# A change to a kernel

A Trainium2 kernel in Tile for eight cores. Each change is traced through the code before it is run; then its result is given, and at the end why.

## The inputs

From the reference program:

~~~python
D_MODEL = 2048
BATCH = 1
SEQ = 512
DEPTH = 1
D_MIX = D_MODEL
D_FOURIER = D_MIX // 2
N_FOURIER_GROUPS = 4
FOURIER_GROUP = D_FOURIER // N_FOURIER_GROUPS
D_MLSTM = D_MIX - D_FOURIER
N_MLSTM_HEADS = 4
HEAD_V = D_MLSTM // N_MLSTM_HEADS
HEAD_QK = HEAD_V // 2
D_QK = N_MLSTM_HEADS * HEAD_QK
N_GATES = 4 * N_MLSTM_HEADS
D_IN = D_FOURIER + 2 * D_QK + 2 * D_MLSTM + N_GATES
CHUNK = 64
D_FF = 5632
CONV_W = 3
N_MOD = 6
EPS = 1e-6
M_INIT = -1e30
kernel_name = "hybrid_fnet_mlstm_convffn_adaln_block"
_drawn_inputs = setup_float32
def setup_float32(seed: int = 0) -> dict:
    key = jax.random.key(0)
    ks = jax.random.split(key, 20)
    f32 = jnp.float32
    H = N_MLSTM_HEADS
    x = jax.random.normal(ks[0], (BATCH, SEQ, D_MODEL), f32)
    c = jax.random.normal(ks[1], (BATCH, D_MODEL), f32)
    w_ada = jax.random.normal(ks[2], (D_MODEL, N_MOD * D_MODEL), f32) * (0.5 * D_MODEL ** -0.5)
    b_ada = 0.02 * jax.random.normal(ks[3], (N_MOD * D_MODEL,), f32)
    norm1_w = 1.0 + 0.02 * jax.random.normal(ks[4], (D_MODEL,), f32)
    w_in = jax.random.normal(ks[5], (D_MODEL, D_IN), f32) * (D_MODEL ** -0.5)
    bi_f = -1.0 + 0.1 * jax.random.normal(ks[6], (H,), f32)
    bf_f = jnp.linspace(3.0, 6.0, H, dtype=f32) + 0.1 * jax.random.normal(ks[7], (H,), f32)
    bi_b = -1.0 + 0.1 * jax.random.normal(ks[8], (H,), f32)
    bf_b = jnp.linspace(3.0, 6.0, H, dtype=f32) + 0.1 * jax.random.normal(ks[9], (H,), f32)
    b_gates = jnp.concatenate([bi_f, bf_f, bi_b, bf_b])
    mlstm_norm_w = 1.0 + 0.02 * jax.random.normal(ks[10], (D_MLSTM,), f32)
    w_out = jax.random.normal(ks[11], (D_MIX, D_MODEL), f32) * (D_MIX ** -0.5)
    norm2_w = 1.0 + 0.02 * jax.random.normal(ks[12], (D_MODEL,), f32)
    w_up = jax.random.normal(ks[13], (D_MODEL, 2 * D_FF), f32) * (D_MODEL ** -0.5)
    w_conv = jax.random.normal(ks[14], (CONV_W, 2 * D_FF), f32) * (CONV_W ** -0.5)
    b_conv = 0.02 * jax.random.normal(ks[15], (2 * D_FF,), f32)
    w_down = jax.random.normal(ks[16], (D_FF, D_MODEL), f32) * (D_FF ** -0.5)
    norm_f_w = 1.0 + 0.02 * jax.random.normal(ks[17], (D_MODEL,), f32)
    return {"x": x, "c": c, "w_ada": w_ada, "b_ada": b_ada, "norm1_w": norm1_w,
            "w_in": w_in, "b_gates": b_gates, "mlstm_norm_w": mlstm_norm_w, "w_out": w_out,
            "norm2_w": norm2_w, "w_up": w_up, "w_conv": w_conv, "b_conv": b_conv,
            "w_down": w_down, "norm_f_w": norm_f_w}
def setup_float32(seed=0):
    import zlib
    import numpy as np
    out = dict(_drawn_inputs(seed))
    spreads = {}
    factors = {'norm1_w': 8.0, 'mlstm_norm_w': 27.951, 'norm2_w': 8.0, 'b_conv': 8.0, 'norm_f_w': 8.182}
    for name, (base, spread) in spreads.items():
        noise = np.random.default_rng([zlib.crc32(name.encode()), seed]).standard_normal(out[name].shape)
        drawn = base * np.exp(spread * noise) if base else spread * noise
        out[name] = __import__('jax').numpy.asarray(drawn.astype(out[name].dtype))
    for name, factor in factors.items():
        out[name] = (out[name] * factor).astype(out[name].dtype)
    return out
def setup_inputs():
    return {k: jnp.asarray(v).astype(jnp.bfloat16) for k, v in setup_float32(0).items()}
~~~

## The kernel

This version passes the check below. Parts that the changes do not touch are left out, as marked.

~~~python
import ml_dtypes
import numpy as np
import concourse.bass as bass
from concourse import mybir
BF = mybir.dt.bfloat16
F32 = mybir.dt.float32
ALU = mybir.AluOpType
ACT = mybir.ActivationFunctionType
GROUPS = [list(range(8))]
AXES = ("core_a", "core_b", "hbm")
EPS = 1e-6
P = 128
SEQ = 512
FF = 704
NCH = 11
# ... lines 16 to 38 left out
def kernel(tc, ins, outs):
# ... lines 40 to 44 left out
    def allgather(dst, src, pat):
        with tc.collective(replica_groups=GROUPS, shared_outs=[dst], sems=1) as cc:
            (recv,) = cc.sems
            inc = cc.remote_dma_broadcast_einops(dst, src, remote_sem=recv, repeat=pat)
            cc.wait_inc(recv, inc, acquire=[dst])
# ... lines 50 to 71 left out
    def alltoall(dst, src, pat="R P S F -> S P R F"):
        with tc.collective(replica_groups=GROUPS, shared_outs=[dst], sems=1) as cc:
            (recv,) = cc.sems
            inc = cc.remote_dma_broadcast_einops(dst, src, remote_sem=recv, rearrange=pat)
            cc.wait_inc(recv, inc, acquire=[dst])
# ... lines 77 to 83 left out
    ):
        pid = nc.sync.partition_id()
        pida = nc.scalar.partition_id()
        pidv = nc.vector.partition_id()
        pidg = nc.gpsimd.partition_id()
        identb = kp.tile([P, 128], BF, name="identb")
        cst = kp.tile([P, 4, 512], BF, name="cst")
        cgsg = kp.tile([P, 2, 2, 256], BF, name="cgsg")
        ftab = kp.tile([P, 5, 128], F32, name="ftab")
        identf, tri_le, tri_ge = ftab[:, 0, :], ftab[:, 1, :], ftab[:, 2, :]
        ones_f = kp.tile([P, 128], F32, name="ones_f")
        ones_b = kp.tile([P, 128], BF, name="ones_b")
# ... lines 96 to 106 left out
        modv = kp.tile([P, 12], F32, name="modv")
        sc = kp.tile([P, 16, 2], BF, name="sc")
        scf = kp.tile([P, 16], F32, name="scf")
        wout = kp.tile([P, 16, 256], BF, name="wout")
        wcs = kp.tile([P, 8, 2, 256], BF, name="wcs")
        wup = kp.tile([P, 16, 1472], BF, name="wup")
        xq = kp.tile([P, 2, 8, 260], F32, name="xq")
        xo = kp.tile([P, 4, 256], BF, name="xo")
        xoT = kp.tile([P, 2, 512], BF, name="xoT")
# ... lines 116 to 132 left out
        ):
            ada_tiles = {}
            ada_src = ins["w_ada"].rearrange("(k p) c -> p k c", p=128)
            def load_ada(i, n=4, pool=None, after=None):
                t = (pool or wap).tile([P, 16, 256], BF, name="wada")
                s = 16 // n
                for q in range(n):
                    load(
                        t[:, s * q : s * q + s, :],
                        ada_src[:, s * q : s * q + s, bass.ds(pid * 256 + i * 2048, 256)],
                        after=after if q == 0 else None,
                    )
                ada_tiles[i] = t
            def calc_ada(i):
                t = ada_tiles[i]
                ps = psm.tile([P, 2, 2], F32, name="sm")
                for h in range(2):
                    for k in range(16):
                        nc.tensor.matmul(
                            ps[:, h, :],
                            lhsT=(t[k // 8][:, k % 8] if i == 5 else t[:, k])[:, h * 128 : h * 128 + 128],
                            rhs=sc[:, k, :],
                            start=(k == 0),
                            stop=(k == 15),
                        )
                mo = modv[:, 2 * i : 2 * i + 2]
                nc.vector.tensor_add(mo, ps[:, :, 0], vec1[:, 16 + 2 * i : 18 + 2 * i])
                nc.vector.tensor_add(mo, mo, ps[:, :, 1])
            wg = p1.tile([P, 16, 16], BF, name="wg")
            wqk = p1.tile([P, 16, 128], BF, name="wqk")
            wuvo = p1.tile([P, 16, 384], BF, name="wuvo")
            xT = p1.tile([P, 16, 512], BF, name="xT")
            pb = p1.tile([P, 4, 384], BF, name="pb")
# ... lines 166 to 191 left out
            for q in range(4):
                src = ins["b_conv"] if q == 0 else ins["w_conv"][q - 1]
                r0 = q * NCH
# ... lines 195 to 205 left out
            def load_up(c0, c1, after=None):
                for q in range(4):
                    for v in range(2):
                        load(
                            wup[:, 4 * q : 4 * q + 4, 768 * v + c0 : 768 * v + c1],
                            upsrc[:, 4 * q : 4 * q + 4, bass.ds(pid * FF + v * 5632 + c0, c1 - c0)],
                            after=after if q == 0 and v == 0 else None,
                        )
            tps = ptp.tile([P, 64], BF, name="tp")
# ... lines 215 to 221 left out
            g1 = p1.tile([P, 16], F32, name="g1")
            shl = p1.tile([P, 16, 2], BF, name="shl")
            wgf = p1.tile([P, 16, 16], F32, name="wgf")
            wg2 = p1.tile([P, 16, 32], BF, name="wg2")
            def x_tile(i):
                xt = xts[i]
                nc.scalar.activation(junk, xt[:], ACT.Square, accum_out=rx[:, i : i + 1])
                for hf in range(2):
                    tp = ptp.tile([P, 8, 128], BF, name="tp")
                    for k in range(8):
                        kk = hf * 8 + k
                        nc.tensor.transpose(tp[:, k, :], xt[:, kk * 128 : kk * 128 + 128], identb[:])
                    nc.vector.tensor_copy(xT[:, hf * 8 : hf * 8 + 8, i * 128 : i * 128 + 128], tp[:])
            x_tile(0)
            x_tile(1)
            wrm = kp.tile([P, 1], F32, name="wrm")
            nc.scalar.activation(wrm[:], eps_t[:], ACT.Sqrt)
            calc_ada(0)
            calc_ada(1)
            load_ada(2)
            load_ada(3)
            load_wout()
            mg = kp.tile([P, 8, 4], F32, name="mg")
            allgather(mg[:], modv[:, 0:4], "R p f -> S p R f")
            for i in range(4):
                nc.gpsimd.tensor_copy(xo[:, i, :], xts[i][:, bass.ds(pidg * 256, 256)])
            x_tile(2)
            nc.vector.scalar_tensor_tensor(
                out=g1[:].rearrange("p (r h) -> p r h", h=2),
                in0=mg[:, :, 2:4],
                scalar=1.0,
                in1=vec1[:, 28:44].rearrange("p (r h) -> p r h", h=2),
                op0=ALU.add,
                op1=ALU.mult,
            )
            shv = shl[:].rearrange("p (r h) e -> p r h e", h=2)
# ... lines 258 to 263 stand in the diff
            qkh = p1.tile([P, 16, 128], BF, name="qkh")
            qkl = p1.tile([P, 16, 128], BF, name="qkl")
            def split(k0, k1):
                for k in range(k0, k1):
                    nc.scalar.mul(qkh[:, k, :], wqk[:, k, :], g1[:, k : k + 1])
# ... lines 269 to 274 stand in the diff
            split(4, 8)
            rxd = pm_.tile([P, 4, 128], F32, name="nmd", bufs=2)
            for i in range(4):
# ... lines 278 to 288 stand in the diff
            gall = p1.tile([P, 4, 16], F32, name="gall")
            hdv = pidv // 2
            gsel = pm_.tile([P, 4, 4], F32, name="gsel")
            gI = [gsel[:, :, 0], gsel[:, :, 2]]
            fg = pm_.tile([P, 2, 4], F32, name="fg")
            lf = pm_.tile([P, 2, 4], F32, name="lf")
            ea = pm_.tile([P, 2, 4], F32, name="ea")
            def gates():
                pgs = psm.tile([P, 16], F32, name="sm")
                for e in range(2):
                    for k in range(16):
                        nc.tensor.matmul(
                            pgs[:],
                            lhsT=shl[:, k, e : e + 1].to_broadcast([P, 128]),
                            rhs=wg[:, k, :],
# ... lines 304 to 306 left out
                nc.vector.tensor_tensor(out=gsh[:], in0=pgs[:], in1=bg[:], op=ALU.add)
                pg = psm.tile([P, 4, 32], F32, name="sm")
                for i in range(4):
                    for k in range(16):
                        nc.tensor.matmul(
                            pg[:, i, :], lhsT=xT[:, k, i * 128 : i * 128 + 128], rhs=wg2[:, k, :], start=(k == 0), stop=(k == 15)
# ... lines 313 to 325 left out
            psw = None
            def shift_half(q):
                for m in range(3):
                    for k in range(8 * q, 8 * q + 8):
                        nc.tensor.matmul(
                            psw[:, q, m, :],
                            lhsT=wuvo[:, k, m * 128 : m * 128 + 128],
                            rhs=shl[:, k, :],
                            start=(k % 8 == 0),
                            stop=(k % 8 == 7),
                        )
# ... lines 337 to 348 left out
            def forget_sums():
                nc.vector.scalar_tensor_tensor(
                    out=lf[:], in0=fg[:], scalar=0.0, in1=ea[:], op0=ALU.min, op1=ALU.subtract
                )
                for d in range(2):
                    rev = slice(None) if d == 0 else slice(None, None, -1)
                    nc.vector.tensor_tensor_scan(
                        out=ex[:, d, rev],
                        data0=lf[:, d, rev],
                        data1=zer[:],
                        initial=0.0,
                        op0=ALU.add,
                        op1=ALU.add,
                    )
                nc.vector.tensor_tensor(out=ex[:], in0=ex[:], in1=lf[:], op=ALU.subtract)
                pf = psm.tile([P, 2, 4], F32, name="sm")
                for d, tri in enumerate((tri_le, tri_ge)):
                    nc.tensor.matmul(pf[:, d, :], lhsT=tri, rhs=lf[:, d, :], start=True, stop=False)
                    nc.tensor.matmul(pf[:, d, :], lhsT=ones_f[:], rhs=ex[:, d, :], start=False, stop=True)
                nc.vector.tensor_copy(Fc[:], pf[:])
                for d in range(2):
                    nc.vector.tensor_tensor(out=av[:, d, :], in0=gI[d], in1=Fc[:, d, :], op=ALU.subtract)
            def scan_rows(d):
                pr = ptp.tile([1, 512], F32, name="tp")
                for i in range(4):
                    nc.tensor.transpose(pr[0:1, i * 128 : i * 128 + 128], av[:, d, i : i + 1], identf)
                arow = pm_.tile([1, 512], F32, name="arow")
                nc.scalar.copy(arow[:], pr[:])
                rev = slice(None) if d == 0 else slice(None, None, -1)
                nc.vector.tensor_tensor_scan(
                    out=mrow[d][:, rev],
                    data0=arow[:, rev],
                    data1=arow[:, rev],
                    initial=-1e30,
                    op0=ALU.max,
                    op1=ALU.max,
                )
            def row_max(d):
                nmb = ptp.tile([P, 512], F32, name="tp")
                nc.tensor.matmul(nmb[:], lhsT=nones[:], rhs=mrow[d][:], start=True, stop=True)
                nmd = pm_.tile([P, 4, 128], F32, name="nmd", bufs=2)
                nmb4 = nmb[:].rearrange("p (i c) -> p i c", i=4)
                nc.vector.tensor_tensor(
                    out=nmd[:], in0=nmb4, in1=ftab[:, 3 + d, :].unsqueeze(1).to_broadcast([P, 4, 128]), op=ALU.add
# ... lines 393 to 399 left out
                    )
                return nmb4
            def guard(d, nmb4):
                mdg = pm_.tile([P, 4, 128], F32, name="nmd", bufs=2)
                nc.vector.tensor_tensor(out=mdg[:], in0=nmb4, in1=identf.unsqueeze(1).to_broadcast([P, 4, 128]), op=ALU.mult)
# ... lines 405 to 455 stand in the diff
                    out=qhl[:, 1, cs_], in0=qf[:, cs_], scalar=sw[:, 0:1], in1=qhl[:, 0, cs_], op0=ALU.add, op1=ALU.subtract
# ... lines 457 to 475 stand in the diff
                    nc.tensor.matmul(
# ... lines 477 to 488 stand in the diff
                    for m in range(3):
                        nc.tensor.matmul(pbr[:, m * 128 : m * 128 + 128], lhsT=ones_b[:], rhs=dgbs[m][:], start=True, stop=True)
                    nc.scalar.copy(brow[:], pbr[:])
                nc.vector.scalar_tensor_tensor(
                    out=pb[:, i, :], in0=pa[:], scalar=rx[:, i : i + 1], in1=brow[:], op0=ALU.mult, op1=ALU.add
                )
                if i == 1:
# ... lines 496 to 524 stand in the diff
                        st[:], lhsT=qk[:, 1, a, i * 128 : i * 128 + 128], rhs=qk[:, 0, b, :], start=(n == 0), stop=(n == 2)
                    )
                for d in range(2):
                    lo, hi = (i * 128, 512) if d == 0 else (0, (i + 1) * 128)
                    nc.vector.scalar_tensor_tensor(
                        out=Pm[d][:, i, lo:hi],
                        in0=st[:, lo:hi],
                        scalar=128.0**-0.5,
                        in1=Dm[d][:, i, lo:hi],
# ... lines 534 to 568 stand in the diff
            for j in range(4):
                for d, tl in pv_lists(j):
                    for n, i in enumerate(tl):
                        nc.tensor.matmul(
                            pden[:, d, j : j + 1],
                            lhsT=Pm[d][:, i, j * 128 : j * 128 + 128],
                            rhs=ones_b[:, 0:1],
# ... lines 576 to 579 left out
            for j in range(4):
                pv = pacc.tile([P, 2, 128], F32, name="acc")
                for d, tl in pv_lists(j):
                    for n, i in enumerate(tl):
                        nc.tensor.matmul(
                            pv[:, d, :],
                            lhsT=Pm[d][:, i, j * 128 : j * 128 + 128],
                            rhs=vs[:, i, :],
                            start=(n == 0),
# ... lines 589 to 594 stand in the diff
            nc.vector.reciprocal(dn[:], dn[:])
            hss = kp.tile([P, 4], F32, name="hss")
            hjk = pm_.tile([P, 128], BF, name="hjk")
            hfa = pm_.tile([P, 4, 128], F32, name="nmd", bufs=2)
            for j in range(4):
                if j % 2 == 0:
                    nc.scalar.mul(hfa[:, j, :], pvs[j][:, 0, :], dn[:, 0, j : j + 1])
                else:
                    nc.vector.tensor_scalar(
                        out=hfa[:, j, :], in0=pvs[j][:, 0, :], scalar1=dn[:, 0, j : j + 1], scalar2=None, op0=ALU.mult
                    )
                nc.vector.scalar_tensor_tensor(
                    out=hfa[:, j, :], in0=pvs[j][:, 1, :], scalar=dn[:, 1, j : j + 1], in1=hfa[:, j, :], op0=ALU.mult, op1=ALU.add
                )
            for j in range(4):
                nc.scalar.activation(hjk[:], hfa[:, j, :], ACT.Square, accum_out=hss[:, j : j + 1])
# ... lines 611 to 624 stand in the diff
            nc.vector.tensor_tensor(
                out=hr[:], in0=hr[:], in1=hgv[:, bass.ds(hdv, 1), 1, :].rearrange("p g i -> p (g i)"), op=ALU.add
# ... lines 627 to 634 stand in the diff
            for j in range(4):
                hg = pm_.tile([P, 128], BF, name="hg", bufs=2)
                nc.vector.scalar_tensor_tensor(
# ... lines 638 to 646 stand in the diff
                out=g2[:], in0=modv[:, 8:10], scalar=1.0, in1=vec1[:, 44:46], op0=ALU.add, op1=ALU.mult
            )
            nc.vector.tensor_tensor(out=gg[:], in0=g2[:], in1=modv[:, 4:6], op=ALU.mult)
            pm_cm.__exit__(None, None, None)
        with tc.sbuf_pool(name="ph2", bufs=1, reuse_waits="tile") as p2:
            wdn = p2.tile([P, 6, 2048], BF, name="wdn")
            x1T = p2.tile([P, 2, 512], BF, name="x1T")
            pw_cm = tc.sbuf_pool(name="pw", bufs=1)
            pw = pw_cm.__enter__()
            yp = []
            yg = []
            for n in range(2):
                ns = slice(n * 128, n * 128 + 128)
                pE = pacc.tile([P, 512], F32, name="acc")
                pO = pacc.tile([P, 512], F32, name="acc")
                for r in range(8):
                    nc.tensor.matmul(pE[:, 0:257], lhsT=wcs[:, r, 0, ns], rhs=fabs[:, r, 0:257], start=(r == 0), stop=(r == 7))
                for r in range(8):
                    nc.tensor.matmul(pO[:, 0:255], lhsT=wcs[:, r, 1, ns], rhs=fabs[:, r, 257:512], start=(r == 0), stop=(r == 7))
                ev = pw.tile([P, 257], F32, name=f"ev{n}")
                nc.scalar.copy(ev[:], pE[:, 0:257])
                y = pw.tile([P, 512], F32, name=f"y{n}")
                nc.vector.tensor_tensor(out=y[:, 1:256], in0=ev[:, 1:256], in1=pO[:, 0:255], op=ALU.subtract)
                nc.vector.tensor_tensor(out=y[:, 511:256:-1], in0=ev[:, 1:256], in1=pO[:, 0:255], op=ALU.add)
                nc.scalar.copy(y[:, 0:257:256], ev[:, 0:257:256])
                nc.vector.scalar_tensor_tensor(
                    out=y[:], in0=y[:], scalar=modv[:, 4 + n : 5 + n], in1=xoT[:, n, :], op0=ALU.mult, op1=ALU.add
                )
                z_ = pw.tile([P, 512], F32, name=f"yg{n}")
                nc.scalar.mul(z_[:], y[:], g2[:, n : n + 1])
                yp.append(y)
                yg.append(z_)
            tps = ptp.tile([P, 64], BF, name="tp")
            nc.tensor.transpose(tps[:, 0:44], rt2[0:44, :], identb[0:44, 0:44])
            nc.vector.tensor_copy(vec2[:], tps[:, 0:44].rearrange("p (a m) -> p a m", a=4))
            xgs = []
# ... lines 683 to 716 stand in the diff
            act = pt.tile([P, 6, 512], BF, name="act")
            nc.vector.memset(act[0:64, 5, :], 0.0)
            def up_w(k, m):
                if m < 5:
                    return wup[:, k, m * 128 : m * 128 + 128]
# ... lines 722 to 724 left out
            pbt = psm.tile([P, NCH], F32, name="sm")
            def beta(m):
                for k in range(16):
                    nc.tensor.matmul(
                        pbt[:, m : m + 1],
                        lhsT=up_w(k, m),
                        rhs=sh2g[:, k // 2, k % 2 : k % 2 + 1],
# ... lines 732 to 736 left out
            def up_mm(m, n):
                if m not in pus:
                    pus[m] = pacc.tile([P, 512], F32, name="acc")
                for r in range(8):
                    up_last[0] = nc.tensor.matmul(
                        pus[m][:], lhsT=up_w(2 * r + n, m), rhs=xgs[n][:, r, :], start=(n == 0 and r == 0), stop=(n == 1 and r == 7)
# ... lines 743 to 759 left out
            def load_down(after):
                nc.gpsimd.memset(wdn[0:64, 5, :], 0.0)
                for k in range(5):
                    for q in range(2):
                        load(
                            wdn[:, k, q * 1024 : q * 1024 + 1024],
                            ins["w_down"][k * 128 : k * 128 + 128, q * 1024 : q * 1024 + 1024],
                            after=after if k == 0 and q == 0 else None,
                        )
                load(wdn[64:128, 5, :], ins["w_down"][640:704, :])
# ... lines 770 to 779 left out
            def conv(m):
                t1 = pt.tile([P, 512], F32, name="t1", bufs=2)
# ... lines 782 to 784 left out
                nc.vector.scalar_tensor_tensor(
                    out=t1[:], in0=z[:, m, 0:512], scalar=vec2[:, 1, m : m + 1], in1=t1[:], op0=ALU.mult, op1=ALU.add
                )
                u = pt.tile([P, 512], BF, name="u", bufs=2)
                nc.vector.scalar_tensor_tensor(
                    out=u[:], in0=z[:, m, 2:514], scalar=vec2[:, 3, m : m + 1], in1=t1[:], op0=ALU.mult, op1=ALU.add
# ... lines 791 to 793 left out
            def finish_tile(m):
                u = conv(m)
                if m < 5:
                    sil[m] = pt.tile([P, 512], BF, name="sa", bufs=2)
                    nc.scalar.activation(sil[m][:], u[:], ACT.Silu)
                elif m == 5:
                    s5 = pt.tile([P, 512], BF, name="sa", bufs=2)
                    nc.scalar.activation(s5[64:128, :], u[0:64, :], ACT.Silu)
                    nc.vector.tensor_tensor(out=act[64:128, 5, :], in0=s5[64:128, :], in1=u[64:128, :], op=ALU.mult)
                else:
                    nc.vector.tensor_tensor(out=act[:, m - 6, :], in0=sil[m - 6][:], in1=u[:], op=ALU.mult)
            for x, m in enumerate(first):
                up_mm(m, 1)
                if x == 0:
                    prb = ptp.tile([P, 512], F32, name="tp")
# ... lines 809 to 815 stand in the diff
                        for e in range(2):
                            load(
                                t[:, 4 * e : 4 * e + 4, :],
# ... lines 819 to 824 stand in the diff
                    finish_tile(first[x - 1])
            conv_consts(((2, 4), (8, 10)))
            x1t = p2.tile([P, 4, 256], BF, name="x1t")
            for n in range(2):
                tp = ptp.tile([P, 512], BF, name="tp")
                for i in range(4):
                    nc.tensor.transpose(tp[:, i * 128 : i * 128 + 128], x1T[:, n, i * 128 : i * 128 + 128], identb[:])
                nc.scalar.copy(x1t[:, :, n * 128 : n * 128 + 128], tp[:].rearrange("p (i c) -> p i c", i=4))
            g2r = p2.tile([P, 256], F32, name="g2r")
            def gate2_row():
                calc_ada(5)
                pgr = psm.tile([P, 256], F32, name="sm")
                for h in range(2):
                    dg = p2.tile([P, 128], F32, name=f"dg{h}")
                    nc.vector.tensor_scalar(
                        out=dg[:], in0=identf, scalar1=modv[:, 10 + h : 11 + h], scalar2=None, op0=ALU.mult
                    )
                    nc.tensor.matmul(pgr[:, h * 128 : h * 128 + 128], lhsT=ones_f[:], rhs=dg[:], start=True, stop=True)
                nc.scalar.copy(g2r[:], pgr[:])
            prev = first[3]
            for m in (2, 8, 3, 9, 5, 4, 10):
# ... lines 846 to 856 left out
                if m == 8:
                    nc.scalar.copy(wup[:, :, 704:768], wup[:, :, 768 + 640 : 768 + 704])
# ... lines 859 to 861 left out
            def down_mm(i, pd, c, ks, first_, last_):
                for n, k in enumerate(ks):
                    nc.tensor.matmul(
                        pd[:],
                        lhsT=act[:, k, i * 128 : i * 128 + 128],
                        rhs=wdn[:, k, c * 512 : c * 512 + 512],
                        start=(first_ and n == 0),
                        stop=(last_ and n == len(ks) - 1),
# ... lines 870 to 876 stand in the diff
            def exchange(i):
                rst = pt.tile([P, 8, 256], BF, name="rst", bufs=2)
# ... lines 879 to 887 stand in the diff
                fp = pt.tile([P, 129], F32, name="fp", bufs=2)
                jk = pt.tile([P, 256], BF, name="jk", bufs=2)
                fss = pt.tile([P, 1], F32, name="fss", bufs=2)
                nc.scalar.activation(jk[:], x2[:], ACT.Square, accum_out=fss[:])
                nc.vector.tensor_tensor(out=fp[:, 0:128].bitcast(BF), in0=x2[:], in1=nfw[:], op=ALU.mult)
                nc.vector.tensor_copy(fp[:, 128:129], fss[:])
                return fp
            def gather(i, fp):
                fr = pt.tile([P, 8, 129], F32, name="fr", bufs=2)
                allgather(fr[:], fp[:], "R p f -> S p R f")
                return fr
            def emit(i, fr):
                rr = pt.tile([P, 1], F32, name="rr", bufs=2)
                nc.vector.reduce_sum(
                    rr[:], fr[:, :, 128:129].rearrange("p r o -> p (r o)"), axis=mybir.AxisListType.X
# ... lines 903 to 905 left out
                ot = pt.tile([P, 8, 256], BF, name="ot", bufs=2)
                nc.vector.tensor_scalar(out=ot[:], in0=fr[:, :, 0:128].bitcast(BF), scalar1=rr[:], scalar2=None, op0=ALU.mult)
# ... lines 908 to 911 left out
            rst = fr = None
            for i in range(4):
                stgs[i] = pt.tile([P, 8, 256], BF, name="stg", bufs=2)
                if i == 0:
                    pds = [pacc.tile([P, 512], F32, name="acc") for c in range(4)]
# ... lines 917 to 923 left out
                        pd = pacc.tile([P, 512], F32, name="acc")
# ... lines 925 to 929 left out
                rst = exchange(i)
# ... lines 931 to 936 left out
~~~

## The check

Each version is built for the chip and then run in the instruction-level simulator with its race detector on. The run must end, and the outputs must be finite and agree with the reference within bounds. A version can fail by a data race, a semaphore race, a deadlock, NaN or inf, wrong values, a read of memory that it has not written, or a refusal by the build. The simulator fills memory that was never written with NaN and refuses most reads of bytes that still belong to an earlier tile. Tile gives a tile its slot at its first write; tiles of one tag take their slots in the order in which the code first writes them, while other ready work may be reordered; a deadlock over slots is found when the kernel is built.

## Change 1, to the kernel above

~~~diff
--- before.py
+++ after.py
@@ -258,6 +258,11 @@
             nc.vector.tensor_copy(shv[:, :, :, 0], mg[:, :, 0:2])
             nc.vector.tensor_tensor(out=shv[:, :, :, 1], in0=mg[:, :, 0:2], in1=shv[:, :, :, 0], op=ALU.subtract)
             x_tile(3)
+            for h in range(2):
+                tp = ptp.tile([P, 512], BF, name="tp")
+                for i in range(4):
+                    nc.tensor.transpose(tp[:, i * 128 : i * 128 + 128], xo[:, i, h * 128 : h * 128 + 128], identb[:])
+                nc.gpsimd.tensor_copy(xoT[:, h, :], tp[:])
             px_cm.__exit__(None, None, None)
             pm_cm = tc.sbuf_pool(name="pm", bufs=1, reuse_waits="tile")
             pm_ = pm_cm.__enter__()
@@ -269,6 +274,11 @@
                     nc.vector.scalar_tensor_tensor(
                         out=qkl[:, k, :], in0=wqk[:, k, :], scalar=g1[:, k : k + 1], in1=qkh[:, k, :], op0=ALU.mult, op1=ALU.subtract
                     )
+            nc.vector.tensor_tensor(
+                out=wgf[:], in0=wg[:], in1=g1[:].unsqueeze(2).to_broadcast([P, 16, 16]), op=ALU.mult
+            )
+            nc.vector.tensor_copy(wg2[:, :, 0:16], wgf[:])
+            nc.vector.tensor_tensor(out=wg2[:, :, 16:32], in0=wgf[:], in1=wg2[:, :, 0:16], op=ALU.subtract)
             split(0, 4)
             nc.scalar.activation(rx[:], rx[:], ACT.Sqrt, scale=1.0 / 2048, bias=eps_t[:])
             nc.vector.reciprocal(rx[:], rx[:])
@@ -278,11 +288,6 @@
                 nc.vector.tensor_scalar(out=rxd[:, i, :], in0=identb[:], scalar1=rx[:, i : i + 1], scalar2=None, op0=ALU.mult)
             rxb = pm_.tile([P, 512], F32, name="rxb")
             split(8, 11)
-            nc.vector.tensor_tensor(
-                out=wgf[:], in0=wg[:], in1=g1[:].unsqueeze(2).to_broadcast([P, 16, 16]), op=ALU.mult
-            )
-            nc.vector.tensor_copy(wg2[:, :, 0:16], wgf[:])
-            nc.vector.tensor_tensor(out=wg2[:, :, 16:32], in0=wgf[:], in1=wg2[:, :, 0:16], op=ALU.subtract)
             split(11, 16)
             sw = p1.tile([P, 4], F32, name="sw")
             gsh = p1.tile([P, 16], F32, name="gsh")
@@ -405,51 +410,56 @@
                 nc.vector.reduce_sum(emv[:, d, :], mdg[:], axis=mybir.AxisListType.X)
                 nc.vector.tensor_tensor(out=emv[:, d, :], in0=emv[:, d, :], in1=Fc[:, d, :], op=ALU.subtract)
                 nc.scalar.activation(emv[:, d, :], emv[:, d, :], ACT.Exp)
+            def scale_v(k0, k1):
+                for k in range(k0, k1):
+                    nc.vector.tensor_scalar(
+                        out=wuvo[:, k, :], in0=wuvo[:, k, :], scalar1=g1[:, k : k + 1], scalar2=None, op0=ALU.mult
+                    )
+            def scale_s(k0, k1):
+                for k in range(k0, k1):
+                    nc.scalar.mul(wuvo[:, k, :], wuvo[:, k, :], g1[:, k : k + 1])
             pq_ = pacc.tile([P, 512], F32, name="acc")
             for k in range(16):
                 nc.tensor.matmul(pq_[:], lhsT=qkh[:, k, :], rhs=xT[:, k, :], start=(k == 0), stop=False)
                 nc.tensor.matmul(pq_[:], lhsT=qkl[:, k, :], rhs=xT[:, k, :], start=False, stop=(k == 15))
-                if k == 6:
-                    prx = ptp.tile([P, 512], F32, name="tp")
-                    nc.tensor.matmul(prx[:], lhsT=ones_f[:], rhs=rxd[:].rearrange("p i c -> p (i c)"), start=True, stop=True)
-                    nc.scalar.copy(rxb[:], prx[:])
-                if k == 5:
+                if k == 3:
                     psq = psm.tile([P, 2], F32, name="sm")
                     for kk in range(16):
                         nc.tensor.matmul(psq[:], lhsT=wqk[:, kk, :], rhs=shl[:, kk, :], start=(kk == 0), stop=(kk == 15))
                     nc.vector.tensor_copy(sw[:, 0:1], psq[:, 0:1])
                     nc.vector.tensor_tensor(out=sw[:, 0:1], in0=sw[:, 0:1], in1=psq[:, 1:2], op=ALU.add)
-                if k == 8:
+                if k == 4:
                     gates()
                     nc.scalar.activation(ea[:], fg[:], ACT.Abs)
                     nc.scalar.activation(ea[:], ea[:], ACT.Exp, scale=-1.0)
                     nc.scalar.activation(ea[:], ea[:], ACT.Ln, bias=1.0)
                     nc.scalar.activation(wrm[:], eps_t[:], ACT.Exp)
-                if k == 10:
+                if k == 6:
+                    prx = ptp.tile([P, 512], F32, name="tp")
+                    nc.tensor.matmul(prx[:], lhsT=ones_f[:], rhs=rxd[:].rearrange("p i c -> p (i c)"), start=True, stop=True)
+                    nc.scalar.copy(rxb[:], prx[:])
+                if k == 9:
                     psw = psm.tile([P, 2, 3, 2], F32, name="sm")
                     shift_half(0)
+                if k == 11:
+                    forget_sums()
+                if k == 12:
+                    shift_half(1)
+                    sw2 = p1.tile([P, 2, 3], F32, name="sw2")
+                    nc.vector.reduce_sum(sw2[:], psw[:], axis=mybir.AxisListType.X)
+                    nc.vector.tensor_tensor(out=sw[:, 1:4], in0=sw2[:, 0, :], in1=sw2[:, 1, :], op=ALU.add)
+                    scale_v(0, 5)
+                    scale_s(5, 7)
                 if k == 13:
-                    forget_sums()
-            shift_half(1)
-            sw2 = p1.tile([P, 2, 3], F32, name="sw2")
-            nc.vector.reduce_sum(sw2[:], psw[:], axis=mybir.AxisListType.X)
-            nc.vector.tensor_tensor(out=sw[:, 1:4], in0=sw2[:, 0, :], in1=sw2[:, 1, :], op=ALU.add)
-            def scale_v(k0, k1):
-                for k in range(k0, k1):
-                    nc.vector.tensor_scalar(
-                        out=wuvo[:, k, :], in0=wuvo[:, k, :], scalar1=g1[:, k : k + 1], scalar2=None, op0=ALU.mult
-                    )
-            def scale_s(k0, k1):
-                for k in range(k0, k1):
-                    nc.scalar.mul(wuvo[:, k, :], wuvo[:, k, :], g1[:, k : k + 1])
+                    scan_rows(0)
+                if k == 15:
+                    scan_rows(1)
             qf = p1.tile([P, 512], F32, name="qf")
             qhl = p1.tile([P, 2, 512], BF, name="qhl")
-            scale_s(0, 2)
             for c0 in (0, 256):
                 cs_ = slice(c0, c0 + 256)
                 nc.vector.tensor_tensor(out=qf[:, cs_], in0=pq_[:, cs_], in1=rxb[:, cs_], op=ALU.mult)
                 nc.scalar.activation(qhl[:, 0, cs_], qf[:, cs_], ACT.Identity, bias=sw[:, 0:1])
-            scale_v(2, 3)
             for c0 in (0, 256):
                 cs_ = slice(c0, c0 + 256)
                 nc.vector.scalar_tensor_tensor(
@@ -457,19 +467,14 @@
                 )
             qks = xq[:].rearrange("p n r f -> p (n r f)")[:, 0:4096].bitcast(BF).rearrange("p (r f) -> p r f", r=8)
             allgather(qks, qhl[:].rearrange("p a t -> p (a t)"), "R p f -> S p R f")
-            scale_s(3, 5)
-            scale_v(5, 8)
-            scale_s(8, 10)
-            scale_v(10, 13)
-            scale_s(13, 14)
-            scale_v(14, 16)
+            scale_v(7, 10)
+            scale_s(10, 13)
+            scale_v(13, 16)
             dgbs = []
             for m in range(3):
                 dgb = p1.tile([P, 128], BF, name=f"dgb{m}")
                 nc.vector.tensor_scalar(out=dgb[:], in0=identb[:], scalar1=sw[:, m + 1 : m + 2], scalar2=None, op0=ALU.mult)
                 dgbs.append(dgb)
-            sh2 = kp.tile([P, 2], BF, name="sh2")
-            sh2g = kp.tile([P, 8, 2], BF, name="sh2g")
             for i in range(4):
                 pa = pacc.tile([P, 384], F32, name="acc")
                 for k in range(16):
@@ -477,12 +482,8 @@
                         pa[:], lhsT=xT[:, k, i * 128 : i * 128 + 128], rhs=wuvo[:, k, :], start=(k == 0), stop=(k == 15)
                     )
                     if i == 0 and k == 10:
-                        scan_rows(0)
-                    if i == 0 and k == 13:
-                        scan_rows(1)
-                    if i == 1 and k == 5:
                         n0 = row_max(0)
-                    if i == 1 and k == 13:
+                    if i == 1 and k == 2:
                         n1 = row_max(1)
                 if i == 0:
                     pbr = ptp.tile([P, 384], F32, name="tp")
@@ -496,29 +497,55 @@
                     guard(0, n0)
                     guard(1, n1)
                 if i == 0:
-                    calc_ada(2)
-                    load_ada(4)
                     load_up(0, 256)
                     load_up(256, 512)
                 if i == 2:
-                    calc_ada(3)
-                    nc.vector.tensor_copy(sh2[:], modv[:, 6:8])
-                    allgather(sh2g[:], sh2[:], "R p f -> S p R f")
-            qk = pm_.tile([P, 2, 2, 512], BF, name="qk")
-            hda = pida // 2
-            nc.scalar.copy(
-                qk[:, 1].rearrange("p b t -> p (b t)"),
-                qks.rearrange("p (g a) t -> p g a t", a=2)[:, bass.ds(hda, 1), 1, :].rearrange("p g t -> p (g t)"),
-            )
-            nc.vector.tensor_copy(
-                qk[:, 0].rearrange("p b t -> p (b t)"),
-                qks.rearrange("p (g a) t -> p g a t", a=2)[:, bass.ds(hdv, 1), 0, :].rearrange("p g t -> p (g t)"),
-            )
+                    qk = pm_.tile([P, 2, 2, 512], BF, name="qk")
+                    hda = pida // 2
+                    nc.scalar.copy(
+                        qk[:, 1].rearrange("p b t -> p (b t)"),
+                        qks.rearrange("p (g a) t -> p g a t", a=2)[:, bass.ds(hda, 1), 1, :].rearrange("p g t -> p (g t)"),
+                    )
+                    nc.vector.tensor_copy(
+                        qk[:, 0].rearrange("p b t -> p (b t)"),
+                        qks.rearrange("p (g a) t -> p g a t", a=2)[:, bass.ds(hdv, 1), 0, :].rearrange("p g t -> p (g t)"),
+                    )
+            sh2 = kp.tile([P, 2], BF, name="sh2")
+            sh2g = kp.tile([P, 8, 2], BF, name="sh2g")
             nc.vector.tensor_copy(vs[:], pb[:, :, 128:256])
             sgo = pm_.tile([P, 4, 128], F32, name="nmd", bufs=2)
             nc.scalar.activation(sgo[:], pb[:, :, 256:384], ACT.Tanh, scale=0.5)
+            folds = {}
+            def fold(r, engine):
+                g, hf = r // 2, r % 2
+                pw = (psm if r in (2, 3) else ptp).tile([P, 2, 256], F32, name="sm" if r in (2, 3) else "tp")
+                for a in range(2):
+                    for t in range(2):
+                        nc.tensor.matmul(
+                            pw[:, a, :],
+                            lhsT=cgsg[:, a, t, hf * 128 : hf * 128 + 128],
+                            rhs=wout[:, 2 * g + t, :],
+                            start=(t == 0),
+                            stop=(t == 1),
+                        )
+                folds[r] = pw
+                if engine:
+                    fold_out(r, engine)
+            def fold_out(r, engine):
+                if engine == "v":
+                    nc.vector.tensor_copy(wcs[:, r], folds[r][:])
+                else:
+                    nc.scalar.copy(wcs[:, r], folds[r][:])
             Pm = Dm
             for i in range(4):
+                if i == 2:
+                    pf_ = ptp.tile([P, 512], F32, name="tp")
+                    for i in range(4):
+                        nc.tensor.matmul(pf_[:], lhsT=pb[:, i, 0:128], rhs=cst[:, i, :], start=(i == 0), stop=(i == 3))
+                    fab = kp.tile([P, 512], BF, name="fab")
+                    nc.scalar.copy(fab[:], pf_[:])
+                    fabs = kp.tile([P, 8, 512], BF, name="fabs")
+                    allgather(fabs[:], fab[:], "R p f -> S p R f")
                 st = pacc.tile([P, 512], F32, name="acc")
                 for n, (a, b) in enumerate(((0, 0), (0, 1), (1, 0))):
                     nc.tensor.matmul(
@@ -534,35 +561,12 @@
                         op0=ALU.mult,
                         op1=ALU.mult,
                     )
-            def fold(r, engine):
-                g, hf = r // 2, r % 2
-                pw = ptp.tile([P, 2, 256], F32, name="tp")
-                for a in range(2):
-                    for t in range(2):
-                        nc.tensor.matmul(
-                            pw[:, a, :],
-                            lhsT=cgsg[:, a, t, hf * 128 : hf * 128 + 128],
-                            rhs=wout[:, 2 * g + t, :],
-                            start=(t == 0),
-                            stop=(t == 1),
-                        )
-                if engine == "v":
-                    nc.vector.tensor_copy(wcs[:, r], pw[:])
-                else:
-                    nc.scalar.copy(wcs[:, r], pw[:])
-            pf_ = ptp.tile([P, 512], F32, name="tp")
-            for i in range(4):
-                nc.tensor.matmul(pf_[:], lhsT=pb[:, i, 0:128], rhs=cst[:, i, :], start=(i == 0), stop=(i == 3))
-            fab = kp.tile([P, 512], BF, name="fab")
-            nc.scalar.copy(fab[:], pf_[:])
-            fabs = kp.tile([P, 8, 512], BF, name="fabs")
             nc.gpsimd.tensor_scalar(out=sgo[:], in0=sgo[:], scalar1=0.5, scalar2=0.5, op0=ALU.mult, op1=ALU.add)
             nc.gpsimd.tensor_tensor(
                 out=sgo[:], in0=sgo[:], in1=mnw[:].unsqueeze(1).to_broadcast([P, 4, 128]), op=ALU.mult
             )
-            for r in range(2):
-                fold(r, "s")
-            calc_ada(4)
+            calc_ada(2)
+            load_ada(4)
             def pv_lists(j):
                 return ((0, list(range(0, j + 1))), (1, list(range(j, 4))))
             pden = psm.tile([P, 2, 4], F32, name="sm")
@@ -589,6 +593,7 @@
                             stop=(n == len(tl) - 1),
                         )
                 pvs.append(pv)
+            calc_ada(3)
             dn = pm_.tile([P, 2, 4], F32, name="dn")
             nc.vector.scalar_tensor_tensor(out=dn[:], in0=pden[:], scalar=-1.0, in1=emv[:], op0=ALU.mult, op1=ALU.max)
             nc.vector.tensor_tensor(out=dn[:], in0=dn[:], in1=pden[:], op=ALU.max)
@@ -611,14 +616,8 @@
             nc.scalar.activation(wrm[:], eps_t[:], ACT.Sqrt)
             hsg = kp.tile([P, 8, 4], F32, name="hsg")
             allgather(hsg[:], hss[:], "R p f -> S p R f")
-            allgather(fabs[:], fab[:], "R p f -> S p R f")
-            for h in range(2):
-                tp = ptp.tile([P, 512], BF, name="tp")
-                for i in range(4):
-                    nc.tensor.transpose(tp[:, i * 128 : i * 128 + 128], xo[:, i, h * 128 : h * 128 + 128], identb[:])
-                nc.vector.tensor_copy(xoT[:, h, :], tp[:])
-            for r in range(2, 5):
-                fold(r, "s")
+            for r in range(4):
+                fold(r, "s" if r < 1 else None)
             hr = kp.tile([P, 4], F32, name="hr")
             hgv = hsg[:].rearrange("p (g e) i -> p g e i", e=2)
             nc.vector.tensor_copy(hr[:], hgv[:, bass.ds(hdv, 1), 0, :].rearrange("p g i -> p (g i)"))
@@ -627,8 +626,8 @@
             )
             nc.scalar.activation(hr[:], hr[:], ACT.Sqrt, scale=1.0 / 256, bias=eps_t[:])
             nc.vector.reciprocal(hr[:], hr[:])
-            for r in range(5, 8):
-                fold(r, "s")
+            for r in range(1, 4):
+                fold_out(r, "s")
             tph = psm.tile([P, 512], BF, name="sm")
             hsb = kp.tile([P, 512], BF, name="hsb")
             hgs = kp.tile([P, 8, 512], BF, name="hgs")
@@ -638,9 +637,13 @@
                     out=hg[:], in0=hfa[:, j, :], scalar=hr[:, j : j + 1], in1=sgo[:, j, :], op0=ALU.mult, op1=ALU.mult
                 )
                 nc.tensor.transpose(tph[:, j * 128 : j * 128 + 128], hg[:], identb[:])
-            hsb_i = nc.vector.tensor_copy(hsb[:], tph[:])
+            nc.vector.tensor_copy(hsb[:], tph[:])
+            for r in range(4, 8):
+                fold(r, "sv"[r % 2])
+            calc_ada(4)
             allgather(hgs[:], hsb[:], "R p f -> S p R f")
-            load_up(512, 704, after=getattr(hsb_i, "ins", hsb_i))
+            nc.vector.tensor_copy(sh2[:], modv[:, 6:8])
+            allgather(sh2g[:], sh2[:], "R p f -> S p R f")
             g2 = kp.tile([P, 2], F32, name="g2")
             gg = kp.tile([P, 2], F32, name="gg")
             nc.vector.scalar_tensor_tensor(
@@ -683,34 +686,42 @@
             ssq = p2.tile([P, 4], F32, name="ssq")
             ssg = p2.tile([P, 8, 4], F32, name="ssg")
             pmx = []
-            for n in range(2):
-                ns = slice(n * 128, n * 128 + 128)
-                pm1 = pacc.tile([P, 512], F32, name="acc")
-                for r in range(8):
-                    nc.tensor.matmul(pm1[:], lhsT=wout[:, 8 + r, ns], rhs=hgs[:, r, :], start=(r == 0), stop=(r == 7))
-                pay = pw.tile([P, 512], BF, name=f"pay{n}")
-                nc.vector.scalar_tensor_tensor(
-                    out=pay[:], in0=pm1[:], scalar=gg[:, n : n + 1], in1=yg[n][:], op0=ALU.mult, op1=ALU.add
-                )
-                xg = xq[:, n].rearrange("p r f -> p (r f)")[:, 0:2048].bitcast(BF).rearrange("p (r f) -> p r f", r=8)
-                allgather(xg, pay[:], "R p f -> S p R f")
-                xgs.append(xg)
-                nc.vector.scalar_tensor_tensor(
-                    out=x1T[:, n, :], in0=pm1[:], scalar=modv[:, 4 + n : 5 + n], in1=yp[n][:], op0=ALU.mult, op1=ALU.add
-                )
-            pss = psm.tile([P, 4], F32, name="sm")
             sqs = []
-            for n in range(2):
-                sq = pw.tile([P, 512], BF, name=f"sq{n}")
-                nc.scalar.activation(sq[:], x1T[:, n, :], ACT.Square)
-                sqs.append(sq)
-            for i in range(4):
+            xgs = [
+                xq[:, n].rearrange("p r f -> p (r f)")[:, 0:2048].bitcast(BF).rearrange("p (r f) -> p r f", r=8)
+                for n in range(2)
+            ]
+            with tc.collective(replica_groups=GROUPS, shared_outs=[xgs[0], xgs[1], ssg[:]], sems=3) as cc:
+                incs = []
                 for n in range(2):
-                    nc.tensor.matmul(
-                        pss[:, i : i + 1], lhsT=sqs[n][:, i * 128 : i * 128 + 128], rhs=ones_b[:, 0:1], start=(n == 0), stop=(n == 1)
-                    )
-            nc.vector.tensor_copy(ssq[:], pss[:])
-            allgather(ssg[:], ssq[:], "R p f -> S p R f")
+                    ns = slice(n * 128, n * 128 + 128)
+                    pm1 = pacc.tile([P, 512], F32, name="acc")
+                    for r in range(8):
+                        nc.tensor.matmul(pm1[:], lhsT=wout[:, 8 + r, ns], rhs=hgs[:, r, :], start=(r == 0), stop=(r == 7))
+                    pay = pw.tile([P, 512], BF, name=f"pay{n}")
+                    nc.vector.scalar_tensor_tensor(
+                        out=pay[:], in0=pm1[:], scalar=gg[:, n : n + 1], in1=yg[n][:], op0=ALU.mult, op1=ALU.add
+                    )
+                    incs.append(
+                        cc.remote_dma_broadcast_einops(xgs[n], pay[:], remote_sem=cc.sems[n], repeat="R p f -> S p R f")
+                    )
+                    nc.vector.scalar_tensor_tensor(
+                        out=x1T[:, n, :], in0=pm1[:], scalar=modv[:, 4 + n : 5 + n], in1=yp[n][:], op0=ALU.mult, op1=ALU.add
+                    )
+                    sq = pw.tile([P, 512], BF, name=f"sq{n}")
+                    nc.scalar.activation(sq[:], x1T[:, n, :], ACT.Square)
+                    sqs.append(sq)
+                pss = psm.tile([P, 4], F32, name="sm")
+                for i in range(4):
+                    for n in range(2):
+                        nc.tensor.matmul(
+                            pss[:, i : i + 1], lhsT=sqs[n][:, i * 128 : i * 128 + 128], rhs=ones_b[:, 0:1], start=(n == 0), stop=(n == 1)
+                        )
+                nc.vector.tensor_copy(ssq[:], pss[:])
+                cc.wait_inc(cc.sems[0], incs[0], acquire=[xgs[0]])
+                incs.append(cc.remote_dma_broadcast_einops(ssg[:], ssq[:], remote_sem=cc.sems[2], repeat="R p f -> S p R f"))
+                cc.wait_inc(cc.sems[1], incs[1], acquire=[xgs[1]])
+                cc.wait_inc(cc.sems[2], incs[2], acquire=[ssg[:]])
             pw_cm.__exit__(None, None, None)
             pt_cm = tc.sbuf_pool(name="pt", bufs=1, reuse_waits="tile")
             pt = pt_cm.__enter__()
@@ -809,7 +820,7 @@
                     nc.tensor.matmul(prb[:], lhsT=ones_f[:], rhs=dg2[:].rearrange("p i c -> p (i c)"), start=True, stop=True)
                     nc.scalar.copy(r2b[:], prb[:])
                     arrived = getattr(up_last[0], "ins", up_last[0])
-                    load_down(arrived)
+                    load_up(512, 704, after=arrived)
                     halves = []
                     for q in range(2):
                         t = pt.tile([P, 8, 256], BF, name="stg", bufs=2)
@@ -819,6 +830,7 @@
                                 ada_src[:, 8 * q + 4 * e : 8 * q + 4 * e + 4, bass.ds(pid * 256 + 5 * 2048, 256)],
                             )
                         halves.append(t)
+                    load_down(None)
                     ada_tiles[5] = halves
                 unpack(m)
                 if x > 0:
@@ -870,7 +882,7 @@
                     )
             def down_evac(i, pd, c):
                 dst = stgs[i][:, 2 * c : 2 * c + 2, :].rearrange("p s c -> p (s c)")
-                if c % 2 == 0:
+                if c != 3:
                     nc.scalar.copy(dst, pd[:])
                 else:
                     nc.vector.tensor_copy(dst, pd[:])
@@ -879,9 +891,16 @@
                 alltoall(rst[:], stgs[i][:])
                 return rst
             def reduce(i, rst):
-                pq = psm.tile([P, 256], F32, name="sm")
-                for r in range(8):
-                    nc.tensor.matmul(pq[:], lhsT=identb[:], rhs=rst[:, r, :], start=(r == 0), stop=(r == 7))
+                if i == 3:
+                    pq = psm.tile([P, 256], F32, name="sm")
+                    for r in range(8):
+                        nc.tensor.matmul(pq[:], lhsT=identb[:], rhs=rst[:, r, :], start=(r == 0), stop=(r == 7))
+                else:
+                    t4 = pt.tile([P, 4, 256], F32, name="t4")
+                    nc.vector.tensor_tensor(out=t4[:], in0=rst[:, 0:4], in1=rst[:, 4:8], op=ALU.add)
+                    nc.vector.tensor_tensor(out=t4[:, 0:2], in0=t4[:, 0:2], in1=t4[:, 2:4], op=ALU.add)
+                    nc.vector.tensor_tensor(out=t4[:, 0], in0=t4[:, 0], in1=t4[:, 1], op=ALU.add)
+                    pq = t4[:, 0]
                 x2 = pt.tile([P, 256], F32, name="x2", bufs=2)
                 nc.vector.tensor_tensor(out=x2[:], in0=pq[:], in1=g2r[:], op=ALU.mult)
                 nc.vector.tensor_tensor(out=x2[:], in0=x2[:], in1=x1t[:, i, :], op=ALU.add)
~~~

### Trace

1. The diff, hunk by hunk.
- After `x_tile(3)`: two `ptp` tiles "tp" `[P, 512]` BF, eight transposes of `xo`, evacuation into `xoT` by `nc.gpsimd.tensor_copy`.
- The `wgf`/`wg2` ops move before `split(0, 4)`.
- q/k loop: `psq`, `gates`, `prx`, `psw`, `forget_sums`, `shift_half(1)`, `scan_rows` get new k values; `scale_v`/`scale_s` move up and are redistributed.
- `pa` loop: `row_max` moves; `calc_ada(2)`, `calc_ada(3)`, `load_ada(4)` and the `sh2` gather leave; the `qk` copies enter at `i == 2`.
- Score loop: `pf_`, `fab` and the `fabs` gather enter at `i == 2`, with an inner `for i in range(4)`.
- `fold` gets delayed evacuation, with `psm` for r = 2, 3; `calc_ada(4)` and the `sh2` gather come after `hsb`; `load_up(512, 704)` moves to the up-projection.
- Payload and `ssg` gathers merge into one collective with three semaphores.
- `stg` halves load before `load_down`; `down_evac` uses ScalarE for c = 0 to 2; `reduce` uses an SBUF tree `t4` for i < 3.

2. First hunk, operands. Which memory holds `tp`? The allocation line of `ptp` is left out, but `nc.tensor.transpose(tp[:, i * 128 : i * 128 + 128], xo[...], identb[:])` writes it. TensorE has no SBUF write port, so a transpose destination is PSUM. `row_max` gives further evidence: `nmb = ptp.tile(...)` is the output of a matmul. So `tp` is a PSUM tile.

3. The reader is `nc.gpsimd.tensor_copy(xoT[:, h, :], tp[:])`. It names the GpSimd engine explicitly, so no engine choice is left to Tile. Its output `xoT` is an SBUF tile in `kp`, which is legal; its input is PSUM, which is not. The Trainium skill's PSUM page states that GpSimd has no PSUM read or write port and that a GpSimd op with a PSUM operand fails the back end's verifier. The removed block evacuated the same data with `nc.vector.tensor_copy(xoT[:, h, :], tp[:])`, where VectorE may read PSUM. The new instruction is emitted unconditionally for h = 0 and h = 1. This is followed to a refusal.

4. Are the other GpSimd instructions in the kernel clean? `nc.gpsimd.tensor_copy(xo[:, i, :], xts[i][...])` reads `xts`, whose allocation is left out, and writes SBUF. The `sgo` ops read `sgo` and `mnw`, which are used as SBUF tiles. None of these lines is new.

5. `wgf`/`wg2` move: they read `wg` and `g1`; `g1` is written before `x_tile(3)`. `gates` reads `wg2` later, at k = 4. This closes.

6. q/k loop: does any scaling of `wuvo` precede a read of the unscaled weights? `shift_half(0)` at k = 9 reads k = 0 to 7; `shift_half(1)` at k = 12 reads 8 to 15, and only then come `scale_v(0, 5)` and `scale_s(5, 7)`. Later calls cover 7–10, 10–13 and 13–16. Each of 16 rows is scaled once, after all unscaled reads in code order, which Tile tracks. `rxb` is filled at k = 6, before `qf`. `scan_rows` follows `forget_sums`, so `av` is written. Closed.

7. "sm" slots: `psw` is open from k = 9 to 12 while `forget_sums` takes `pf` at k = 11. The old code likewise held `psw` from k = 10 past the `forget_sums` of k = 13, so two slots are evidenced by that earlier overlap. In "tp", `n0` is opened in i = 0, then `pbr`, then `n1` in i = 1; `pbr` is read out into `brow` before `n1` needs its slot, so two slots suffice. `calc_ada(3)` runs while `pden` is open, again two.

8. `fold` for r = 0 to 3: r = 0 is evacuated at once; r = 1 stays in "tp", r = 2 and 3 in "sm". By then `dn` has read `pden`, so both "sm" slots can be free. `fold_out(1..3)` precedes `tph`. No cycle appears with two slots each.

9. Score loop. What is `i` after the inserted block? Outer trips i = 0 and 1 are ordinary. At outer i = 2 the block runs `for i in range(4)` for `pf_`, leaving `i` at 3. Then `st` is computed with `lhsT=qk[:, 1, a, 384 : 512]` and multiplied into `Pm[d][:, 3, ...]`. Outer i = 3 does the same again. Since `Pm = Dm`, tile 3 is multiplied by the scaled scores twice and tile 2 keeps the bare decay weights. Those tiles feed `pden` and `pv`. Values would be finite but wrong, a second fault that needs a completed run to show.

10. `pb` readiness for `pf_`: all four `pb[:, i, :]` are written by the end of the `pa` loop. `fab` and `fabs` are each allocated before use. `qk` at `i == 2` follows the gather into `qks`. Closed.

11. `sh2` reads `modv[:, 6:8]` after `calc_ada(3)`; `gg` reads `modv[:, 4:6]` after `calc_ada(2)`; `g2` reads `modv[:, 8:10]` after `calc_ada(4)`. `load_ada(4)` follows `calc_ada(2)`. Writers precede readers in every case.

12. Merged collective: semaphore 0 counts the n = 0 payload, 1 the n = 1 payload, 2 `ssg`; each has its own wait with its own increment and acquire. Three transfers do not share a count. Closed for the printed lines.

13. Tail: `load_up(512, 704, after=arrived)` writes `wup` columns; the copy `wup[:, :, 704:768]` at m = 8 follows it in code. `first` is left out, so which of its tiles read those columns cannot be checked here. `t4` is `[P, 4, 256]` F32, 4 KiB per partition; its adds read SBUF `rst` and write SBUF on VectorE. `pq[:]` then slices `t4[:, 0]`. ScalarE reading `pd` from PSUM in `down_evac` is legal.

14. Ranking. The GpSimd read of a PSUM tile is illegal on every schedule and is rejected while the kernel is built, before anything executes. The reused `i` would give wrong numbers, but only in a run that the build does not allow. The forecast is a refusal by the build at `nc.gpsimd.tensor_copy(xoT[:, h, :], tp[:])`.

Verdict before the run: the build refuses it (chance of passing: 2 in 100).

### Result

The version was refused by the build.

~~~text
ValueError: I-408 (InstTensorCopy): ins[0], tensor 'tp_403', is in PSUM, which the Pool engine (nc.gpsimd) cannot read or write, and the compiler refuses it. Issue this instruction on nc.vector or nc.scalar, or give it a tensor in SBUF
~~~

## Why change 1 failed

Another version passed the same check. Against the failing version (the hunks that bear on the fault; one other is left out):

~~~diff
--- before.py
+++ after.py
@@ -258,11 +258,6 @@
             nc.vector.tensor_copy(shv[:, :, :, 0], mg[:, :, 0:2])
             nc.vector.tensor_tensor(out=shv[:, :, :, 1], in0=mg[:, :, 0:2], in1=shv[:, :, :, 0], op=ALU.subtract)
             x_tile(3)
-            for h in range(2):
-                tp = ptp.tile([P, 512], BF, name="tp")
-                for i in range(4):
-                    nc.tensor.transpose(tp[:, i * 128 : i * 128 + 128], xo[:, i, h * 128 : h * 128 + 128], identb[:])
-                nc.gpsimd.tensor_copy(xoT[:, h, :], tp[:])
             px_cm.__exit__(None, None, None)
             pm_cm = tc.sbuf_pool(name="pm", bufs=1, reuse_waits="tile")
             pm_ = pm_cm.__enter__()
@@ -438,6 +433,12 @@
                     prx = ptp.tile([P, 512], F32, name="tp")
                     nc.tensor.matmul(prx[:], lhsT=ones_f[:], rhs=rxd[:].rearrange("p i c -> p (i c)"), start=True, stop=True)
                     nc.scalar.copy(rxb[:], prx[:])
+                if k == 7:
+                    for h in range(2):
+                        tp = ptp.tile([P, 512], BF, name="tp")
+                        for i in range(4):
+                            nc.tensor.transpose(tp[:, i * 128 : i * 128 + 128], xo[:, i, h * 128 : h * 128 + 128], identb[:])
+                        nc.scalar.copy(xoT[:, h, :], tp[:])
                 if k == 9:
                     psw = psm.tile([P, 2, 3, 2], F32, name="sm")
                     shift_half(0)
@@ -540,8 +541,8 @@
             for i in range(4):
                 if i == 2:
                     pf_ = ptp.tile([P, 512], F32, name="tp")
-                    for i in range(4):
-                        nc.tensor.matmul(pf_[:], lhsT=pb[:, i, 0:128], rhs=cst[:, i, :], start=(i == 0), stop=(i == 3))
+                    for t in range(4):
+                        nc.tensor.matmul(pf_[:], lhsT=pb[:, t, 0:128], rhs=cst[:, t, :], start=(t == 0), stop=(t == 3))
                     fab = kp.tile([P, 512], BF, name="fab")
                     nc.scalar.copy(fab[:], pf_[:])
                     fabs = kp.tile([P, 8, 512], BF, name="fabs")
~~~

The added evacuation `nc.gpsimd.tensor_copy(xoT[:, h, :], tp[:])` reads a PSUM tile on GpSimd. `tp` comes from `ptp.tile([P, 512], BF, name="tp")` and is the destination of `nc.tensor.transpose`; TensorE can write only PSUM. `xoT`, from `kp`, is the output and is not the operand complained of.

The message names exactly this: an `InstTensorCopy` whose `ins[0]`, tensor `tp_403`, is in PSUM, which the Pool engine cannot read or write. The rule is stated by the message, and the PSUM page of the Trainium skill has it too: GpSimd has no PSUM port. The block that the change removed used `nc.vector.tensor_copy` for the same data, and that protected the earlier kernel.

The repair deletes the block after `x_tile(3)` and puts it at `k == 7` with `nc.scalar.copy(xoT[:, h, :], tp[:])`. ScalarE may read PSUM, so the fault is cured. The new place in the loop is not what cures it: the change of engine is.

The renamed loop variable `t` removes a separate fault that the build never let run: the inner `for i in range(4)` left `i` at 3 for the rest of that trip (not run).

On a chip. The build refuses this version, so no program exists and nothing reaches a chip.

The trace in hindsight. The forecast was right, and step 3 decided it; step 2 supplied the premise by inferring PSUM from the transpose and from the matmul into `nmb`, though the allocation of `ptp` is left out. The message confirms that inference.

One item of step 1 is false: it lists `prx` among the parts that get new k values, but `prx` stands at `k == 6` before and after the change, and only its place among the `if` lines moves. The verdict does not rest on it. Recounted: `scale_v` and `scale_s` cover 0–5, 5–7, 7–10, 10–13 and 13–16, each row once; `t4` is 4 × 256 × 4 bytes, 4 KiB.

Step 9 named a second fault, the overwritten `i`; the passing version does not have it. Its wrong values are not run. The slot counts in steps 7 and 8 rest on left-out pool lines, and step 13 leaves `first` open; the refusal settles none of these.

To carry over. When a change moves an evacuation to `nc.gpsimd`, trace each operand to its pool or to the instruction that wrote it: a tile written by a TensorE matmul or transpose is in PSUM, which GpSimd cannot read.
